# A change to a kernel

A Trainium2 kernel in raw Bass. Each change is traced through the code before it is run; then its result is given, and at the end why.

## The inputs

From the reference program:

~~~python
D_MODEL = 1024
BATCH = 1
SEQ = 512
DEPTH = 2
DEC_BATCH = 8
DEC_SEQ = 1
PAST_LEN = 2048
PAGE_SIZE = 128
PLE_DIM = 256
N_MIXERS = 2
N_A = (DEPTH + 1) // 2
N_B = DEPTH // 2
EPS = 1e-6
ML_HEADS = 4
ML_DV = D_MODEL // ML_HEADS
ML_DK = ML_DV // 2
ML_CHUNK = 64
ML_HK = ML_HEADS * ML_DK
ML_IN = 2 * ML_HK + 2 * D_MODEL + 2 * ML_HEADS
FORGET_BIAS = 3.0
SW_HEADS = 16
SW_KV_HEADS = 4
SW_HD = D_MODEL // SW_HEADS
SW_GROUP = SW_HEADS // SW_KV_HEADS
WINDOW = 128
SW_BLOCK = WINDOW
SW_IN = (SW_HEADS + 2 * SW_KV_HEADS) * SW_HD
ROPE_THETA = 10000.0
D_FF = 2816
CONV_W = 3
kernel_name = "hybrid_mlstm_swa_convffn_decode_step"
_drawn_inputs = setup_inputs
def setup_inputs(seed: int = 0) -> dict:
    key = jax.random.key(seed)
    ks = iter(jax.random.split(key, 32))
    def nrm(shape, scale=1.0):
        return jax.random.normal(next(ks), shape, jnp.float32) * scale
    nbuf = min(WINDOW, PAST_LEN)
    D = D_MODEL
    return {
        "x_prompt": nrm((BATCH, SEQ, D)),
        "x_sample": nrm((DEC_BATCH, DEC_SEQ, D)),
        "p_prompt": nrm((DEPTH, BATCH, SEQ, PLE_DIM)),
        "p_sample": nrm((DEPTH, DEC_BATCH, DEC_SEQ, PLE_DIM)),
        "state_mlstm_C": nrm((N_A, DEC_BATCH, ML_HEADS, ML_DK, ML_DV)),
        "state_mlstm_n": nrm((N_A, DEC_BATCH, ML_HEADS, ML_DK)),
        "state_mlstm_m": nrm((N_A, DEC_BATCH, ML_HEADS)),
        "cache_swa_k": nrm((N_B, DEC_BATCH, nbuf, SW_KV_HEADS, SW_HD)),
        "cache_swa_v": nrm((N_B, DEC_BATCH, nbuf, SW_KV_HEADS, SW_HD)),
        "state_conv": nrm((DEPTH, DEC_BATCH, CONV_W - 1, 2 * D_FF)),
        "g_pre_mix": 1.0 + nrm((DEPTH, D), 0.02),
        "g_post_mix": 1.0 + nrm((DEPTH, D), 0.02),
        "g_pre_ffn": 1.0 + nrm((DEPTH, D), 0.02),
        "g_post_ffn": 1.0 + nrm((DEPTH, D), 0.02),
        "g_ple": 1.0 + nrm((DEPTH, D), 0.02),
        "ml_w_in": nrm((N_A, D, ML_IN), D ** -0.5),
        "ml_b_gate": nrm((N_A, 2 * ML_HEADS), 0.1) + jnp.repeat(jnp.array([0.0, FORGET_BIAS], jnp.float32), ML_HEADS),
        "ml_w_out": nrm((N_A, D, D), D ** -0.5),
        "sw_w_in": nrm((N_B, D, SW_IN), D ** -0.5),
        "sw_sinks": nrm((N_B, SW_HEADS), 0.5),
        "sw_w_out": nrm((N_B, SW_HEADS * SW_HD, D), (SW_HEADS * SW_HD) ** -0.5),
        "ffn_w_up": nrm((DEPTH, D, 2 * D_FF), D ** -0.5),
        "ffn_conv_w": nrm((DEPTH, CONV_W, 2 * D_FF), CONV_W ** -0.5),
        "ffn_conv_b": nrm((DEPTH, 2 * D_FF), 0.02),
        "ffn_w_down": nrm((DEPTH, D_FF, D), D_FF ** -0.5),
        "ple_w_proj": nrm((DEPTH, PLE_DIM, D), PLE_DIM ** -0.5),
        "ple_w_gate": nrm((DEPTH, D, D), D ** -0.5),
    }
def setup_inputs(seed=0):
    import zlib
    import numpy as np
    out = dict(_drawn_inputs(seed))
    spreads = {}
    factors = {'g_post_ffn': 3.377, 'g_ple': 200.0, 'sw_sinks': 8.0}
    for name, (base, spread) in spreads.items():
        noise = np.random.default_rng([zlib.crc32(name.encode()), seed]).standard_normal(out[name].shape)
        drawn = base * np.exp(spread * noise) if base else spread * noise
        out[name] = __import__('jax').numpy.asarray(drawn.astype(out[name].dtype))
    for name, factor in factors.items():
        out[name] = (out[name] * factor).astype(out[name].dtype)
    return out
~~~

## The kernel

This version passes the check below. Parts that the changes do not touch are left out, as marked.

~~~python
from contextlib import ExitStack
import concourse.bass as bass
from concourse import mybir
F32 = mybir.dt.float32
F32R = mybir.dt.float32r
BF16 = mybir.dt.bfloat16
ALU = mybir.AluOpType
ACT = mybir.ActivationFunctionType
AXX = mybir.AxisListType.X
P = 128
D = 1024
KT = D // P
SEQ, DEC = 512, 8
T = SEQ + DEC
HT = T // 2
# ... lines 16 to 24 left out
PAST, WINDOW, THETA = 2048, 128, 10000.0
# ... lines 26 to 36 left out
SPLIT = 3
STAGES = [("kv", 12, KT), ("qo", 12, KT), ("mout", KT, KT),
          ("up0", UP, KT), ("down0", 2 * KT, DKH), ("pw0", 2, KT), ("ple0", KT, KT),
# ... lines 40 to 44 left out
CHUNK0, SLOT, USED, BEFORE = {}, {}, {}, {}
NRING, NEXTRA = 3, 5
SQA = 5
FIRST, BESIDE = 7, 5
# ... lines 49 to 54 stand in the diff
for _s in ORDER:
    CHUNK0[_s] = _c
    for _k in range(COUNT[_s]):
        if _s == "mout" and _k >= NRING:
# ... lines 59 to 61 left out
        elif _s[:2] == "up" and SPLIT <= _k < 2 * SPLIT:
            _slot = NRING + _k - SPLIT
# ... lines 64 to 71 left out
READ0, YREAD0, ACC0, SUM, MA0 = {}, {}, {}, {}, {}
_r = _y = _a = _n = _m = 0
for _s in ORDER:
    READ0[_s], YREAD0[_s], ACC0[_s], MA0[_s] = _r, _y, _a, _m
# ... lines 76 to 82 stand in the diff
        _m += SPLIT
    if _s == "qkv":
        _a += 1 + KT
    for _h in (0, 1) if _s in ("mout", "sout", "down0", "down1") else (0,) if _s == "qkv" else ():
        _n += 1
        SUM[_s, _h] = _n
XSET = {"kv": 0, "mout": KT, "up0": 2 * KT, "ple0": 4 * KT, "qkv": 6 * KT, "sout": 7 * KT, "up1": 7 * KT + 4 * NB + 1,
        "ple1": 9 * KT + 4 * NB + 1}
SQ0 = {"kv": 0, "up0": KT, "ple0": 3 * KT, "up1": 5 * KT, "ple1": 7 * KT}
# ... lines 92 to 94 left out
PREROOT = {(s, q): 2 * i + q + 1 for i, s in enumerate(("up0", "ple0", "up1", "ple1")) for q in range(2)}
GROUPED = {sq: n + 1 for n, sq in enumerate(sq for sq in PREROOT if sq[0][:2] != "up" or sq[1])}
POST = {"up0": "mout", "ple0": "down0", "up1": "sout", "ple1": "down1"}
# ... lines 98 to 114 left out
def build(nc, g):
    with ExitStack() as ctx:
# ... lines 117 to 152 left out
        cv = sb("cv", [P, T])
        rotated = at("rotated", [P, 2, T], sb.top)
        sq = sb("sq", [P, 2, T])
        acc = sb("acc", [P, T])
        rstd = sb("rstd", [P, T])
# ... lines 158 to 177 left out
        sg = [u[:, r, 2:2 + T] for r in range(2)] + [gate_more[:, r, :] for r in range(2)]
# ... lines 179 to 198 left out
        pwo = em("pwo", [P, KT, T])
# ... lines 200 to 278 left out
        sp = u[:, 0, 2:3 + WINDOW]
# ... lines 280 to 298 left out
        s_mm, s_read = sem("chunk_done"), sem("tile_read")
        s_eps, s_h = sem("eps_set"), sem("embedding_added")
        s_xh, s_xr, s_sq, s_squ = sem("x_high"), sem("x_ready"), sem("squared"), sem("squares_summed")
        s_acc, s_ss, s_root, s_rootp = sem("acc_done"), sem("sum_ready"), sem("root_ready"), sem("pre_root_ready")
        s_yr, s_dve, s_act = sem("y_read"), sem("dve_step"), sem("act_step")
        s_ma, s_pw, s_pwr = sem("first_half_done"), sem("p_product"), sem("p_product_read")
# ... lines 305 to 311 left out
        s_sig, s_side = sem("sigmoid_done"), sem("side_read")
        s_psq = sem("ple_square")
        s_out, s_ystored = sem("stored"), sem("y_stored")
# ... lines 315 to 338 left out
        s_spn, s_spt, s_sptr, s_spv, s_satt = (sem("sample_soft"), sem("sample_turned"), sem("sample_turn_read"),
                                              sem("sample_pv"), sem("sample_att"))
        s_rotl = sem("last_rotated")
        s_spz, s_spw, s_sprow = sem("sample_soft_zero"), sem("sample_pv_rows"), sem("sample_pv_rows_read")
# ... lines 343 to 349 stand in the diff
        def ahead(stage, k):
            while k >= COUNT[stage]:
                stage, k = ORDER[ORDER.index(stage) + 1], k - COUNT[stage]
            return stage, k
        def depth(c):
            return next(DEPTHK[s] for s in reversed(ORDER) if CHUNK0[s] <= c)
        def halves(ap):
            return ap.rearrange("p (q t) -> p q t", q=2)
        def bank(stage, c):
            if stage[:2] == "up":
                return side if c == 2 else tile[c % 2 if c < SPLIT else (c + 1) % 2]
            if stage[:4] == "down":
                return tile[(c + 1) % 2]
            if stage[:3] == "ple":
                return side if c == 2 else tile[(c + 1) % 2 if c < SPLIT else c % 2]
            if stage == "kv":
                return (tile[0], tile[1], side, sums)[c] if c < SPLIT + 1 else tile[c % 2]
            if stage == "qkv" and c == 0:
                return side
            return tile[c % 2]
# ... lines 370 to 408 left out
        HALF = KT // 2 * P
        first_weights, front_in = [g.weights["kv"][c, :, 0:HALF] for c in range(2)], g.front
        @block.sync
        def _(sp):
            sp.dma_start(h[:, 0, :], g.x[:, 0, :]).then_inc(s_x, 16)
            sp.dma_start(h[:, 1, :], g.x[:, 1, :]).then_inc(s_x_tile[0], 16)
            for k in range(2, 4):
                sp.dma_start(h[:, k, :], g.x[:, k, :]).then_inc(s_x_tile[k - 1], 16)
            for c in range(2):
                sp.dma_start(raw[c][:, HALF:2 * HALF], g.weights["kv"][c, :, HALF:2 * HALF]).then_inc(s_raw[c], 16)
            sp.dma_start(h[:, 4:6, :], g.x[:, 4:6, :]).then_inc(s_x_mid, 16)
            sp.dma_start(h[:, 6:KT, :], g.x[:, 6:KT, :]).then_inc(s_x_rest, 16)
            def load(stage, k):
                c = CHUNK0[stage] + k
                if BEFORE[c] is not None:
                    sp.wait_ge(s_mm, BEFORE[c] + 1)
                if stage == "mout" and k == NRING:
                    sp.wait_ge(s_st_t, 1)
                if stage == "mout" and k == NRING + 1:
                    for b in range(2):
                        sp.wait_ge(s_cst[b], 16 * DEC // 2)
                if stage == "mout" and k == NRING + 2:
                    sp.wait_ge(s_num, NB * NH)
                if stage == "mout" and k == NRING + 3:
# ... lines 433 to 439 stand in the diff
                    sp.wait_ge(s_pv, 4 * NB)
                    sp.wait_ge(s_out, 16 * STORED_L0)
                if stage == "sout" and k == KT - 1:
                    sp.wait_ge(s_spw, 1)
                sp.dma_start(raw[SLOT[c]][:, 0:DEPTHK[stage] * P], g.weights[stage][k]).then_inc(s_raw[SLOT[c]], 16)
            for stage in ORDER:
                for k in range(2 if stage == "kv" else 0, COUNT[stage]):
                    load(stage, k)
                    if stage == "kv" and k == 2:
                        sp.dma_start(const[:, 0:C_CAUSAL], g.const[:, 0:C_CAUSAL]).then_inc(s_const, 16)
                        sp.dma_start(const[:, C_CAUSAL:], g.const[:, C_CAUSAL:]).then_inc(s_const_rest, 16)
# ... lines 451 to 460 stand in the diff
            made = Chain(pool, s_made)
            pool.wait_ge(s_const_rest, 16)
            made.did(nc.gpsimd.memset(bandB[:], 0.0))
# ... lines 464 to 476 left out
            made.link(nc.gpsimd.tensor_tensor(partsB[:, 0, :], partsB[:, 0, :], partsB[:, 1, :], ALU.add))
            for e, column in enumerate((bandB[:, :, 0, 0, 0], bandB[:, :, 1, 1, HD])):
                made.did(nc.gpsimd.tensor_tensor(column, partsB[:, 0, :], partsB[:, 2, :], ALU.add))
            pool.wait_ge(s_mm, CHUNK0["qkv"] + 2)
# ... lines 481 to 488 left out
        def last_rotation(pool):
            pool.wait_ge(s_mm, CHUNK0["qkv"] + COUNT["qkv"])
            clear_between(soft_late)
            pool.wait_ge(s_read, READ0["qkv"] + LASTQ + 1)
# ... lines 493 to 520 left out
        def _(pool):
# ... lines 522 to 525 left out
            nc.gpsimd.memset(cv[0:32, :], 0.0).then_inc(s_rows0, 1)
# ... lines 527 to 533 left out
            for b in range(2):
                pool.wait_ge(s_mm, 3 + b)
                pool.dma_start(cring[:, b], g.c_in[b]).then_inc(s_cin[b], 16)
            pool.wait_ge(s_mm, 5)
            pool.dma_start(convw[:], g.convw[0]).then_inc(s_cw, 16)
            pool.dma_start(prev[:], g.conv_prev[0]).then_inc(s_cw, 16)
# ... lines 540 to 552 left out
            pool.wait_ge(s_vturn, 1)
            for a in range(4):
                pool.dma_start(g.v_rows.rearrange("b (i a f) -> b i a f", a=4, f=32)[:, :, a, :],
                               vturn[32 * a + 32 - DEC:32 * a + 32]).then_inc(s_vst, 16)
# ... lines 557 to 569 stand in the diff
                if b < NH:
                    pool.wait_ge(s_wcol, 1)
                    pool.wait_ge(s_turned, 1)
                    scale_keys(nc.gpsimd, b)
# ... lines 574 to 587 left out
            pool.dma_start(g.n_s, nst[:]).then_inc(s_out, 16)
            pool.dma_start(g.m_all, mout[:]).then_inc(s_out, 16)
# ... lines 590 to 602 left out
            pool.wait_ge(s_out, 16 * stored)
            pool.wait_ge(s_cps, 16)
            for layer in range(NL):
                up, down, ple = f"up{layer}", f"down{layer}", f"ple{layer}"
                if layer:
                    pool.wait_ge(s_hid, FT)
                    pool.wait_ge(s_out, 16 * stored)
                    pool.dma_start(convw[:], g.convw[layer]).then_inc(s_cw, 16)
# ... lines 611 to 616 stand in the diff
                pool.dma_start(pin[:], g.p[layer]).then_inc(s_p, 16)
                if layer == 0:
                    pool.wait_ge(s_mm, CHUNK0["ple0"] + 1 + NEXTRA)
# ... lines 620 to 624 left out
                    pool.dma_start(g.k_p, qk[:, 0:2, SEQ - WINDOW:SEQ]).then_inc(s_out, 16)
                    pool.dma_start(g.v_p, vs[:, :, SEQ - WINDOW:SEQ]).then_inc(s_out, 16)
                    pool.dma_start(g.k_s, kc[:, :, :, 1:WINDOW + 1]).then_inc(s_out, 16)
                    pool.wait_ge(s_vtr, 3)
                    pool.dma_start(g.v_s[WINDOW - 1], vnew[:]).then_inc(s_out, 16)
                    last_rotation(pool)
                    pool.wait_ge(s_ss, SUM["qkv", 0])
                    nc.gpsimd.memset(acc[:], 0.0).then_inc(s_acc, 1)
# ... lines 633 to 636 left out
            pool.wait_ge(s_out, 16 * stored)
        @block.scalar
        def _(act):
            chain = Chain(act, s_act)
            def high(stage, k):
                c = CHUNK0[stage] + k
                j, n = SLOT[c], depth(c) * P
                act.wait_ge(s_raw[j], 16 * USED[c])
                nc.scalar.activation(wH[j][:, 0:n], raw[j][:, 0:n], ACT.Copy).then_inc(s_high, 1)
# ... lines 646 to 656 left out
            def group_sums(stage, q):
                act.wait_ge(s_psum, GROUPED[stage, q])
                nc.scalar.activation(square(stage, q, 0), sums[:, q, 0:HT], ACT.Copy).then_inc(s_psumr, 1)
            def inputs(stage, k, q, layer, norm):
# ... lines 661 to 663 left out
                nc.scalar.activation(square(stage, q, k), h[:, k, tokens(q)], ACT.Square).then_inc(s_sq, 1)
            def y_unit(stage, y, c, q):
                if stage[:4] == "down":
                    if q == 0:
                        act.wait_ge(s_ma, MA0[stage] + 1)
                    else:
                        act.wait_ge(s_mm, CHUNK0[stage] + COUNT[stage])
                    src, k, acc0 = bank(stage, c)[:, q, 0:HT], c, ACC0[stage] + 1
                else:
                    if q == 0:
                        act.wait_ge(s_ma, MA0[stage] + c + 1)
                    else:
                        act.wait_ge(s_mm, CHUNK0[stage] + c + 1)
                    src, k, acc0 = unit_bank(stage, c, q), c, ACC0[stage] + 1 + KT * q
                nc.scalar.activation(y[:, k, tokens(q)], src, ACT.Copy)
                if k >= 2:
                    act.wait_ge(s_acc, acc0 + k - 1)
                nc.scalar.activation(sq[:, k % 2, tokens(q)], src, ACT.Square).then_inc(s_yr, 1)
            def first_high(c, half):
                act.wait_ge(s_raw[c] if half else s_raw0[c], 16)
                part = slice(half * HALF, (half + 1) * HALF)
                nc.scalar.activation(wH[c][:, part], raw[c][:, part], ACT.Copy).then_inc(s_high if half else s_high0, 1)
# ... lines 686 to 709 left out
            nc.scalar.activation(gpart[:], sums[:, 0, 0:HT], ACT.Copy).then_inc(s_gpart, 1)
# ... lines 711 to 755 left out
            def sigmoids(k0, k1):
                act.wait_ge(s_read, READ0["qo"] + NH + k1)
                nc.scalar.activation(kvq[:, NH + k0:NH + k1, :], kvq[:, NH + k0:NH + k1, :], ACT.Sigmoid).then_inc(s_sigo, 1)
# ... lines 759 to 782 left out
            def feed_forward(layer, mixer, y, beside):
                up, down, pw, ple = f"up{layer}", f"down{layer}", f"pw{layer}", f"ple{layer}"
                if layer:
                    act.wait_ge(s_out, 16 * STORED_L0)
# ... lines 787 to 823 left out
                def hid_high(p):
                    act.wait_ge(s_gated, FT * layer + p + 1)
                    nc.scalar.activation(touch[:], eps[:], ACT.Copy)
                    nc.scalar.activation(hidH[:, p, :], cv[:], ACT.Copy).then_inc(s_hh, 1)
                for c in range(UP):
# ... lines 829 to 838 left out
                    act.wait_ge(s_read, READ0[up] + c + 1)
# ... lines 840 to 842 left out
                for c in range(COUNT[down] - 2):
# ... lines 844 to 847 left out
                    if c % 2:
                        k = c // 2
                        act.wait_ge(s_mm, CHUNK0[down] + c + 1)
                        src = bank(down, k)[:, :, 0:HT]
                        nc.scalar.activation(halves(y_down[:, k, :]), src, ACT.Copy)
                        if k >= 2:
                            act.wait_ge(s_acc, ACC0[down] + k)
                        nc.scalar.activation(halves(sq[:, k % 2, :]), src, ACT.Square).then_inc(s_yr, 1)
                high(pw, 0)
                load_sqrt()
                def p_copy(j):
                    for q in range(2):
                        if j % 4 == 3 and q == 1:
                            act.wait_ge(s_mm, CHUNK0[pw] + j // 4 + 1)
                        else:
                            act.wait_ge(s_pw, 2 * (KT - 1) * layer + 2 * j + q + 1 - j // 4)
                        nc.scalar.activation(pwo[:, j, tokens(q)], p_bank(j)[:, q, 0:HT], ACT.Copy).then_inc(s_pwr, 1)
                def ple_input(k, q):
                    inputs(ple, k, q, layer, G_PLE)
                y_unit(down, y_down, KT - 1, 0)
                root(down, 0, cg)
                for k in range(3):
                    ple_input(k, 0)
                high(pw, 1)
                y_unit(down, y_down, KT - 1, 1)
                ple_input(3, 0)
                p_copy(0)
                root(down, 1, cg)
# ... lines 876 to 879 left out
                ple_input(6, 0)
                p_copy(3)
                ple_input(7, 0)
# ... lines 883 to 898 stand in the diff
                group_sums(ple, 1)
                high(ple, 4)
                pre_root(ple, 1)
                for c in range(5, KT):
                    high(ple, c)
                def sigmoid(c):
# ... lines 905 to 913 stand in the diff
                        nc.scalar.activation(pxH[:, c, :], h[:, c, :], ACT.Copy,
                                             scale=gains[:, layer + 1, G_PRE_MIX, c:c + 1]).then_inc(s_xh, 1)
                        if c >= 2:
                            act.wait_ge(s_acc, ACC0["qkv"] + c)
                        nc.scalar.activation(sq[:, c % 2, :], h[:, c, :], ACT.Square).then_inc(s_psq, 1)
# ... lines 919 to 922 left out
                for c in range(2, 6):
                    sigmoid(c + 1)
                    next_high(c)
                    if c == 3 and layer + 1 < NL:
                        high("qkv", 0)
                next_high(6)
                if layer + 1 < NL:
                    high("qkv", 1)
# ... lines 931 to 936 left out
            def rotate(t):
                act.wait_ge(s_read, READ0["qkv"] + t + 1)
# ... lines 939 to 1010 left out
        def _(pe):
# ... lines 1012 to 1027 left out
            def chunk(stage, k0, x, fresh=False, between=lambda k: None):
# ... lines 1029 to 1037 left out
                mm.then_inc(s_mm, 1)
            def free_after(stage, k0):
                r = READ0[stage]
                if stage == "kv":
                    if k0 == SPLIT:
                        pe.wait_ge(s_gread, 1)
                    else:
                        pe.wait_ge(s_read, r + (k0 - 3 if k0 < SPLIT + 3 else k0 - 1))
                elif stage[:2] == "up" or stage[:3] == "ple":
                    pe.wait_ge(s_read, r + (k0 - 2 if k0 < SPLIT + 2 else k0 - 1))
                elif r + k0 >= 2:
                    pe.wait_ge(s_read, r + k0 - 1)
            def square_group(stage, q, part):
                pe.wait_ge(s_sq, SQ0[stage] + KT * q + 4 * part + 4)
                if part == 0:
                    pe.wait_ge(s_root, ROOT[POST[stage], q])
                for j in range(4):
                    mm = nc.tensor.matmul(sums[32 * j:32 * j + 32, q, 0:HT], ones[:, 0:32], square(stage, q, 4 * part + j),
                                          start=(part == 0), stop=(part == 1), skip_group_check=True)
                if part:
                    mm.then_inc(s_psum, 1)
            def square_sum(stage, q):
                if (stage, q) in GROUPED:
                    pe.wait_ge(s_psumr, GROUPED[stage, q])
                else:
                    pe.wait_ge(s_root, ROOT[POST[stage], q])
# ... lines 1064 to 1071 stand in the diff
                    if stage[:4] == "down":
                        pe.wait_ge(s_rootp, PREROOT["up" + stage[4], 1])
                mm = nc.tensor.matmul(sums[:, q, 0:HT], ones, acc[:, tokens(q)], start=True, stop=whole)
                if whole:
                    mm.then_inc(s_ss, 1)
                    return
                pe.wait_ge(s_yr, YREAD0[stage] + (KT * (q + 1) if stage[:4] != "down" else KT + q))
                nc.tensor.matmul(sums[:, q, 0:HT], ones, sq[:, (KT - 1) % 2, tokens(q)], start=False, stop=True
                                 ).then_inc(s_ss, 1)
            X = (xH, xL)
            def gate_parts(k):
                for q in range(2):
                    j = 2 * (k % 2) + q
                    mm = nc.tensor.matmul(sums[32 * j:32 * j + 32, 0, 0:HT], wg[:, k, :], h[:, k, tokens(q)],
# ... lines 1086 to 1117 left out
            def first_chunk(c, k0, k1):
# ... lines 1119 to 1122 left out
                if k1 == KT:
                    mm.then_inc(s_mm, 1)
# ... lines 1125 to 1177 left out
            def scores(n):
                if n == 0:
                    pe.wait_ge(s_read, READ0["mout"] - 1)
# ... lines 1181 to 1187 left out
            def outer(n, j0, j1):
                if n == 0 and j0 == 0:
                    pe.wait_ge(s_read, READ0["mout"])
# ... lines 1191 to 1240 left out
            def first_units(stage):
                for k0, k1 in ((0, 4), (4, 6), (6, KT)):
                    for c in range(2):
# ... lines 1244 to 1249 left out
                        if k1 == KT:
                            mm.then_inc(s_ma, 1)
            def mixer_units(stage, q, between):
                for k0 in range(KT):
# ... lines 1254 to 1260 left out
                    if n >= 4:
                        pe.wait_ge(s_yr, YREAD0[stage] + n - 3)
# ... lines 1263 to 1276 left out
                    mm.then_inc(s_mm if q else s_ma, 1)
                    if q == 0:
                        between(k0)
            def first_half(stage, c, freed, between=lambda k: None):
# ... lines 1281 to 1288 left out
                mm.then_inc(s_ma, 1)
            def second_half(stage, c, k0, k1):
# ... lines 1291 to 1295 left out
                if k1 == KT:
                    mm.then_inc(s_mm, 1)
            def last_chunk(stage):
                c = CHUNK0[stage] + KT - 1
                weights_ready(c)
                for q in range(2):
                    for k in range(KT):
                        mm = half_product(c, k, X, k, q, bank(stage, KT - 1)[:, q, 0:HT], k == 0, k == KT - 1)
                    mm.then_inc(s_mm if q else s_ma, 1)
            def feed_forward(layer, mixer, beside):
                up, down, pw, ple = f"up{layer}", f"down{layer}", f"pw{layer}", f"ple{layer}"
# ... lines 1307 to 1331 left out
                for k0 in range(KT - 1):
                    for part in range(2):
                        c = d0 + 2 * k0 + part
                        if k0 == 0:
                            pe.wait_ge(s_hid, FT * layer + (part + 1) * DKH)
                        weights_ready(c)
                        if part == 0:
                            if k0 < 2:
                                pe.wait_ge(s_read, READ0[up] + UP - 1 + k0)
                            else:
                                pe.wait_ge(s_yr, YREAD0[down] + k0 - 1)
                        for k in range(DKH):
                            mm = product(c, k, hid, part * DKH + k, bank(down, k0), k == 0 and part == 0,
                                         k == DKH - 1 and part == 1)
                        mm.then_inc(s_mm, 1)
                pe.wait_ge(s_yr, YREAD0[down] + KT - 2)
                for q in range(2):
                    out = bank(down, KT - 1)[:, q, 0:HT]
                    for part in range(2):
                        c = d0 + 2 * (KT - 1) + part
                        if q == 0:
                            weights_ready(c)
# ... lines 1354 to 1360 stand in the diff
                    if q == 0:
                        mm.then_inc(s_ma, 1)
                pe.wait_ge(s_pr, layer + 1)
                for j in range(KT):
                    c, jj = CHUNK0[pw] + j // 4, j % 4
                    if jj == 0:
                        weights_ready(c)
                    for q in range(2):
                        if j >= 2:
                            pe.wait_ge(s_pwr, 2 * KT * layer + 2 * (j - 2) + q + 1)
                        for k in range(EKT):
                            mm = half_product(c, EKT * jj + k, (pH, pL), k, q, p_bank(j)[:, q, 0:HT], k == 0, k == EKT - 1)
                        mm.then_inc(s_mm if jj == 3 and q == 1 else s_pw, 1)
                    if j == 0:
                        y_sum(down, 1)
# ... lines 1376 to 1400 left out
            def turn_values():
                pe.wait_ge(s_read, READ0["qkv"] + 2)
                pe.wait_ge(s_side, KT)
# ... lines 1404 to 1411 left out
            def window_scores(gi):
                gp, n = divmod(gi, 4)
                if gi < BESIDE:
                    pe.wait_ge(s_read, READ0["qkv"] + FIRST + gi)
# ... lines 1416 to 1418 left out
                if gi == BESIDE + 1:
                    pe.wait_ge(s_read, READ0["qkv"] + LASTQ + 1)
# ... lines 1421 to 1518 left out
            def first_chunks():
                def tiles(c, k0, k1):
# ... lines 1521 to 1523 left out
                    if k1 == KT:
                        mm.then_inc(s_mm, 1)
# ... lines 1526 to 1531 left out
                pe.wait_ge(s_acc, ACC0["qkv"] + KT + 1)
# ... lines 1533 to 1586 left out
        def _(dve):
            chain = Chain(dve, s_dve)
            def low(stage, k):
                c = CHUNK0[stage] + k
                j, n = SLOT[c], depth(c) * P
                dve.wait_ge(s_high, c + 1)
                nc.vector.tensor_tensor(wL[j][:, 0:n], raw[j][:, 0:n], wH[j][:, 0:n].bitcast(F32),
                                        ALU.subtract).then_inc(s_low, 1)
# ... lines 1595 to 1600 left out
            def fold_squares(stage, q):
# ... lines 1602 to 1605 left out
                nc.vector.tensor_tensor(tiles[:, 0, :], tiles[:, 0, :], tiles[:, 1, :], ALU.add).then_inc(s_fold, 1)
# ... lines 1607 to 1612 left out
            def residual(post, pre, y, layer, g_post, g_pre):
                def step(k, q):
                    n = ADD0[post] + KT * q
                    if k < KT:
                        if n + k >= 2:
                            dve.wait_ge(s_added, n + k - 1)
                        nc.vector.scalar_tensor_tensor(
                            out=update(k), in0=y[:, k, tokens(q)], scalar=gains[:, layer, g_post, k:k + 1],
                            in1=cg[:, tokens(q)], op0=ALU.mult, op1=ALU.mult).then_inc(s_update, 1)
# ... lines 1622 to 1628 left out
            def scaled_read(stage, c, dst, rows=P, scale=1.0):
                dve.wait_ge(s_mm, CHUNK0[stage] + c + 1)
                nc.vector.scalar_tensor_tensor(out=halves(dst), in0=bank(stage, c)[0:rows, :, 0:HT], scalar=scale,
                                               in1=halves(rstd[0:rows, :]), op0=ALU.mult, op1=ALU.mult
                                               ).then_inc(s_read, 1)
                dve.wait_ge(s_read, READ0[stage] + c + 1)
            def first_read(stage, c, dst):
                dve.wait_ge(s_ma, MA0[stage] + c + 1)
                nc.vector.tensor_tensor(dst[:, tokens(0)], bank(stage, c)[:, 0, 0:HT], rstd[:, tokens(0)], ALU.mult)
            def second_read(stage, c, dst):
                dve.wait_ge(s_mm, CHUNK0[stage] + c + 1)
                nc.vector.tensor_tensor(dst[:, tokens(1)], bank(stage, c)[:, 1, 0:HT], rstd[:, tokens(1)], ALU.mult
                                        ).then_inc(s_read, 1)
                dve.wait_ge(s_read, READ0[stage] + c + 1)
            def add_unit(stage, c, q):
                dve.wait_ge(s_yr, YREAD0[stage] + KT * q + c + 1)
                dve.wait_ge(s_acc, ACC0[stage] + 1 + KT * q + c)
                nc.vector.tensor_tensor(acc[:, tokens(q)], acc[:, tokens(q)], sq[:, c % 2, tokens(q)], ALU.add
                                        ).then_inc(s_acc, 1)
            def clear_acc():
                nc.vector.memset(acc[:], 0.0).then_inc(s_acc, 1)
            def first_low(c, half):
                dve.wait_ge(s_high if half else s_high0, c + 1)
                part = slice(half * HALF, (half + 1) * HALF)
# ... lines 1653 to 1676 left out
            nc.vector.tensor_tensor(squares[:, 0, :], squares[:, 0, :], squares[:, 1, :], ALU.add).then_inc(s_sqadd, 1)
# ... lines 1678 to 1911 left out
            def feed_forward(layer, mixer, y, beside):
                up, down, pw, ple = f"up{layer}", f"down{layer}", f"pw{layer}", f"ple{layer}"
# ... lines 1914 to 1963 left out
                def conv(c):
# ... lines 1965 to 1969 left out
                    nc.vector.scalar_tensor_tensor(out=dst[:, 0:SEQ], in0=ur[:, 1:SEQ + 1], scalar=taps[:, r, 1:2],
                                                   in1=dst[:, 0:SEQ], op0=ALU.mult, op1=ALU.add).then_inc(s_c1, 1)
# ... lines 1972 to 1974 left out
                    nc.vector.scalar_tensor_tensor(out=dst[:, 0:SEQ], in0=ur[:, 0:SEQ], scalar=taps[:, r, 0:1],
                                                   in1=dst[:, 0:SEQ], op0=ALU.mult, op1=ALU.add).then_inc(s_cc, 1)
                    if r:
                        dve.wait_ge(s_silu, FT * layer + c // 2 + 1)
                        dve.wait_ge(s_cc, UP * layer + c + 1)
                        nc.vector.tensor_tensor(cv[:], cg[:], cv[:], ALU.mult).then_inc(s_gated, 1)
# ... lines 1981 to 1984 left out
                for c in range(UP):
                    read_up(c)
                    if c == 0:
                        low(up, 4)
                        low(up, 5)
                    if c > SPLIT:
                        low(*ahead(up, c + 2))
# ... lines 1992 to 1994 left out
                for c in range(COUNT[down] - 2):
                    low(down, c + 2)
# ... lines 1997 to 1999 left out
                    if c % 2:
                        k = c // 2
                        dve.wait_ge(s_yr, YREAD0[down] + k + 1)
# ... lines 2003 to 2008 stand in the diff
                    step(k, 0)
                    if k == 6:
                        low(pw, 1)
# ... lines 2012 to 2019 stand in the diff
                for c in range(2):
                    first_read(ple, c, sg[c])
                low(ple, 3)
# ... lines 2023 to 2025 left out
                low(ple, 4)
                gate_read(2)
                low(ple, 5)
# ... lines 2029 to 2031 left out
                def embed_square(c):
                    dve.wait_ge(s_psq, c + 1)
                    dve.wait_ge(s_acc, ACC0["qkv"] + c + 1)
                    nc.vector.tensor_tensor(acc[:], acc[:], sq[:, c % 2, :], ALU.add).then_inc(s_acc, 1)
                def gated_sum(c):
                    if c:
                        dve.wait_ge(s_h, KT * layer + c)
                    dve.wait_ge(s_sig, KT * layer + c + 1)
                    dve.wait_ge(s_pwr, 2 * KT * layer + 2 * c + 2)
                    nc.vector.tensor_tensor(cv[:], sg[c % 4], pwo[:, c, :], ALU.mult).then_inc(s_side, 1)
                    dve.wait_ge(s_side, KT * layer + c + 1)
                    nc.vector.tensor_tensor(h[:, c, :], h[:, c, :], cv[:], ALU.add).then_inc(s_h, 1)
                    if not last:
                        if c:
                            embed_square(c - 1)
                        dve.wait_ge(s_xh, XSET["qkv"] + c + 1)
                        nc.vector.scalar_tensor_tensor(out=pxL[:, c, :], in0=h[:, c, :],
                                                       scalar=gains[:, layer + 1, G_PRE_MIX, c:c + 1],
                                                       in1=pxH[:, c, :].bitcast(F32), op0=ALU.mult, op1=ALU.subtract
# ... lines 2051 to 2070 stand in the diff
                gated_sum(2)
                low(ple, 6)
                gate_read(4)
                gated_sum(3)
                low(ple, 7)
                gate_read(5)
                gated_sum(4)
                if not last:
                    low("qkv", 0)
# ... lines 2080 to 2084 left out
                else:
                    gate_read(7)
                    low("qkv", 1)
# ... lines 2088 to 2092 left out
            def rope_products(t):
# ... lines 2094 to 2100 left out
                nc.vector.tensor_tensor(cv[:], rotated[:, t % 2, :], sin_t[:], ALU.mult).then_inc(s_rotr, 1)
# ... lines 2102 to 2123 left out
            def sample_queries(G):
                if G == 0:
# ... lines 2126 to 2128 left out
                    nc.vector.tensor_copy(kc[:, :, :, WINDOW], qk[:, 0:2, SEQ:T].rearrange("p g b -> p b g")).then_inc(s_qp, 1)
# ... lines 2130 to 2146 left out
            def sample_normalise():
# ... lines 2148 to 2150 left out
                nc.vector.tensor_scalar(sp, sp, sst[:, 6:7], None, ALU.mult).then_inc(s_spn, 1)
                dve.wait_ge(s_spn, 1)
                nc.vector.tensor_scalar(spd, ident, sp[:, WINDOW:WINDOW + 1], None, ALU.mult).then_inc(s_spn, 1)
# ... lines 2154 to 2300 left out
def kernel(**inputs):
# ... lines 2302 to 2312 left out
    qo = seq(0, NH) + seq(2 * hk + D, KT)
# ... lines 2314 to 2324 left out
    for layer in range(NL):
# ... lines 2326 to 2392 left out
    return tuple(np.ascontiguousarray(x) for x in outputs)
~~~

## The check

Each version is built for the chip and then run in the instruction-level simulator with its race detector on. The run must end, and the outputs must be finite and agree with the reference within bounds. A version can fail by a data race, a semaphore race, a deadlock, NaN or inf, wrong values, a read of memory that it has not written, or a refusal by the build. The simulator fills memory that was never written with NaN and refuses most reads of bytes that still belong to an earlier tile.

## Change 1, to the kernel above

~~~diff
--- before.py
+++ after.py
@@ -49,6 +49,8 @@
 LASTQ = COUNT["qkv"] - 1
 MADE = 17
 BOTH = 6
+COPIES = tuple((r, min(r + 32, WINDOW - 1)) for r in range(0, WINDOW, 32))
+PIECES = (slice(0, HT), slice(HT, HT + HT // 2), slice(HT + HT // 2, T))
 QUERIED = 6
 MOUT_EXTRA = (1, 2, 0, 3, 4)
 _ring, _c, _last, _uses = 0, 0, {}, {}
@@ -76,7 +78,7 @@
     if _s in ("mout", "sout"):
         _y, _a, _m = _y + 2 * KT, _a + 2 * KT, _m + KT
     elif _s[:4] == "down":
-        _y, _a, _m = _y + KT + 1, _a + KT, _m + 1
+        _y, _a, _m = _y + KT + 1, _a + KT + 1, _m + 1
     elif _s[:2] != "pw":
         _r += COUNT[_s]
     if _s[:2] == "up" or _s[:3] == "ple":
@@ -343,7 +345,7 @@
         s_z, s_soft, s_norm, s_tu, s_tua, s_tud, s_pv = (
             sem("shift_ready"), sem("soft_exp"), sem("soft_ready"), sem("soft_turned"),
             sem("soft_read_act"), sem("soft_read_dve"), sem("pv_done"))
-        STORED_L0 = 10
+        STORED_L0 = 12
         block = ctx.enter_context(nc.Block())
         def tokens(q):
             return slice(q * HT, (q + 1) * HT)
@@ -433,7 +435,7 @@
                     sp.wait_ge(s_cps, 16)
                 if stage == "mout" and k == NRING + 4:
                     sp.wait_ge(s_afin, NH + 1)
-                    sp.wait_ge(s_out, 16 * 5)
+                    sp.wait_ge(s_out, 16 * 2)
                 if stage[:3] == "ple" and k == 1:
                     sp.wait_ge(s_mm, CHUNK0["pw" + stage[3]])
                 if stage == "sout" and k == NRING:
@@ -451,10 +453,10 @@
             for k0, k1 in ((0, 4), (4, 6), (6, 7)):
                 sp.wait_ge(s_h, KT + k1)
                 sp.dma_start(g.y[:, k0:k1, :], h[:, k0:k1, :]).then_inc(s_ystored, 16)
-            for q in range(2):
-                sp.wait_ge(s_h, 2 * KT + q)
-                sp.dma_start(g.y[:, KT - 1, tokens(q)], h[:, KT - 1, tokens(q)]).then_inc(s_ystored, 16)
-            sp.wait_ge(s_ystored, 16 * 5)
+            for i, piece in enumerate(PIECES):
+                sp.wait_ge(s_h, 2 * KT + i)
+                sp.dma_start(g.y[:, KT - 1, piece], h[:, KT - 1, piece]).then_inc(s_ystored, 16)
+            sp.wait_ge(s_ystored, 16 * 6)
         def update(k):
             return cv[:, k % 2 * HT:(k % 2 + 1) * HT]
         def band_and_sinks(pool):
@@ -557,13 +559,7 @@
             pool.wait_ge(s_vst, 16 * 4)
             for a in range(4):
                 pool.dma_start(vrows[32 * a:32 * a + DEC, :], g.v_rows).then_inc(s_vrow, 16)
-            pool.wait_ge(s_mm, CHUNK0["qo"])
-            pool.dma_start(g.conv_old, g.conv_prev[:, :, :, 1, :]).then_inc(s_out, 16)
-            for i in range(2):
-                pool.wait_ge(s_mm, CHUNK0["qo"] + 1 + i)
-                r0, r1 = i * WINDOW // 2, (i + 1) * WINDOW // 2 - i
-                pool.dma_start(g.v_s[r0:r1], g.vc_in[r0 + 1:r1 + 1]).then_inc(s_out, 16)
-            stored = 3
+            stored = 0
             for b in range(DEC):
                 pool.wait_ge(s_cnew, b + 1)
                 pool.dma_start(g.c_s[b], cring[:, b % 2]).then_inc(s_cst[b % 2], 16)
@@ -611,6 +607,13 @@
                     pool.dma_start(prev[:], g.conv_prev[layer]).then_inc(s_cw, 16)
                 pool.wait_ge(s_afin if layer == 0 else s_rope, NH + 1 if layer == 0 else 2 + KT)
                 nc.gpsimd.memset(u[:, :, 0:2], 0.0).then_inc(s_pad, 1)
+                if layer == 0:
+                    for i, (r0, r1) in enumerate(COPIES):
+                        pool.wait_ge(s_mm, CHUNK0["up0"] + 4 * i + 4)
+                        pool.dma_start(g.v_s[r0:r1], g.vc_in[r0 + 1:r1 + 1]).then_inc(s_out, 16)
+                    pool.wait_ge(s_mm, CHUNK0["up0"] + 4 * len(COPIES) + 4)
+                    pool.dma_start(g.conv_old, g.conv_prev[:, :, :, 1, :]).then_inc(s_out, 16)
+                    stored += len(COPIES) + 1
                 pool.wait_ge(s_hid, FT * (layer + 1))
                 pool.dma_start(g.newrows[layer], newrows[:]).then_inc(s_out, 16)
                 stored += 1
@@ -883,16 +886,16 @@
                 high(ple, 0)
                 p_copy(4)
                 p_copy(5)
+                high(ple, 1)
                 ple_input(0, 1)
                 group_sums(ple, 0)
-                high(ple, 1)
                 p_copy(6)
+                high(ple, 2)
                 ple_input(1, 1)
                 p_copy(7)
                 ple_input(2, 1)
                 pre_root(ple, 0)
                 ple_input(3, 1)
-                high(ple, 2)
                 for k in range(4, KT):
                     ple_input(k, 1)
                 high(ple, 3)
@@ -905,9 +908,9 @@
                     act.wait_ge(s_read, READ0[ple] + c + 1)
                     nc.scalar.activation(sg[c % 4], sg[c % 4], ACT.Sigmoid).then_inc(s_sig, 1)
                 def last_sigmoid():
-                    for q in range(2):
-                        act.wait_ge(s_read, READ0[ple] + KT + q)
-                        nc.scalar.activation(sg[3][:, tokens(q)], sg[3][:, tokens(q)], ACT.Sigmoid).then_inc(s_sig, 1)
+                    for i, piece in enumerate(PIECES):
+                        act.wait_ge(s_read, READ0[ple] + KT + i)
+                        nc.scalar.activation(sg[3][:, piece], sg[3][:, piece], ACT.Sigmoid).then_inc(s_sig, 1)
                 def next_high(c):
                     if layer + 1 < NL:
                         act.wait_ge(s_h, KT * layer + c + 1)
@@ -1064,8 +1067,8 @@
                     pe.wait_ge(s_fold, int(stage[2]) + 1)
                 nc.tensor.matmul(sums[:, q, 0:HT], ones, square(stage, q, 0), start=True, stop=True).then_inc(s_squ, 1)
             def y_sum(stage, q):
-                whole = stage[:4] != "down" and q == 0
-                n = KT - 1 if stage[:4] == "down" else 2 * KT - 1 if q else KT
+                whole = q == 0
+                n = KT if q == 0 or stage[:4] == "down" else 2 * KT - 1
                 pe.wait_ge(s_acc, ACC0[stage] + 1 + n)
                 if q == 0:
                     pe.wait_ge(s_root, ROOT[stage, 0] - 1)
@@ -1354,7 +1357,7 @@
                         for k in range(DKH):
                             mm = half_product(c, k, hid, part * DKH + k, q, out, k == 0 and part == 0,
                                               k == DKH - 1 and part == 1)
-                            if q == 1 and part == 0 and k == 3:
+                            if q == 1 and part == 0 and k == 4:
                                 y_sum(down, 0)
                         if q == 1:
                             mm.then_inc(s_mm, 1)
@@ -2003,6 +2006,10 @@
                         dve.wait_ge(s_acc, ACC0[down] + k + 1)
                         nc.vector.tensor_tensor(acc[:], acc[:], sq[:, k % 2, :], ALU.add).then_inc(s_acc, 1)
                 low(pw, 0)
+                dve.wait_ge(s_yr, YREAD0[down] + KT)
+                dve.wait_ge(s_acc, ACC0[down] + KT)
+                nc.vector.tensor_tensor(acc[:, tokens(0)], acc[:, tokens(0)], sq[:, (KT - 1) % 2, tokens(0)], ALU.add
+                                        ).then_inc(s_acc, 1)
                 step = residual(down, ple, y_down, layer, G_POST_FFN, G_PLE)
                 one_over(down, 0, cg[:, tokens(0)])
                 for k in range(KT + 2):
@@ -2012,8 +2019,8 @@
                 one_over(down, 1, cg[:, tokens(1)])
                 for k in range(KT + 2):
                     step(k, 1)
-                    if k in (1, 3, 5):
-                        low(ple, k // 2)
+                    if k in (1, 3, 4):
+                        low(ple, {1: 0, 3: 1, 4: 2}[k])
                 def gate_read(c):
                     (scaled_read if c > 1 else second_read)(ple, c, sg[c % 4])
                 pre_one_over(ple, 0)
@@ -2051,20 +2058,33 @@
                                                        ).then_inc(s_xr, 1)
                 def last_chunk():
                     n, c = KT * (layer + 1), KT - 1
+                    def read(i):
+                        piece, q = PIECES[i], int(i > 0)
+                        from0 = slice(piece.start - HT * q, piece.stop - HT * q)
+                        if i == 0:
+                            dve.wait_ge(s_ma, MA0[ple] + SPLIT + 1)
+                        if i == 1:
+                            dve.wait_ge(s_mm, CHUNK0[ple] + KT)
+                        nc.vector.tensor_tensor(sg[3][:, piece], bank(ple, c)[:, q, from0], rstd[:, piece], ALU.mult
+                                                ).then_inc(s_read, 1)
+                    def gate(i):
+                        piece = PIECES[i]
+                        dve.wait_ge(s_sig, n + i)
+                        nc.vector.tensor_tensor(cv[:, piece], sg[3][:, piece], pwo[:, c, piece], ALU.mult).then_inc(s_side, 1)
+                    def add(i):
+                        piece = PIECES[i]
+                        dve.wait_ge(s_side, n + i)
+                        nc.vector.tensor_tensor(h[:, c, piece], h[:, c, piece], cv[:, piece], ALU.add).then_inc(s_h, 1)
                     dve.wait_ge(s_h, n - 1)
-                    for q in range(2):
-                        if q == 0:
-                            dve.wait_ge(s_ma, MA0[ple] + SPLIT + 1)
-                        else:
-                            dve.wait_ge(s_mm, CHUNK0[ple] + KT)
-                        nc.vector.tensor_tensor(sg[3][:, tokens(q)], bank(ple, c)[:, q, 0:HT], rstd[:, tokens(q)], ALU.mult
-                                                ).then_inc(s_read, 1)
-                        dve.wait_ge(s_sig, n + q)
-                        nc.vector.tensor_tensor(cv[:, tokens(q)], sg[3][:, tokens(q)], pwo[:, c, tokens(q)], ALU.mult
-                                                ).then_inc(s_side, 1)
-                        dve.wait_ge(s_side, n + q)
-                        nc.vector.tensor_tensor(h[:, c, tokens(q)], h[:, c, tokens(q)], cv[:, tokens(q)], ALU.add
-                                                ).then_inc(s_h, 1)
+                    read(0)
+                    gate(0)
+                    add(0)
+                    read(1)
+                    read(2)
+                    gate(1)
+                    gate(2)
+                    add(1)
+                    add(2)
                 gated_sum(0)
                 gated_sum(1)
                 gate_read(3)
~~~

### Trace

**Step 1. The hunks in order.**
- Constants: `COPIES` and `PIECES` are added.
- `_a` for down becomes `KT + 1`, which shifts `ACC0` for every later stage.
- `STORED_L0` goes 10 to 12. The mout load wait on `s_out` goes 5 to 2.
- SP: the last y chunk is stored in three pieces, and the final wait is `16 * 6`.
- Pool: three early DRAM copies are removed (`stored = 3` to 0). Five copies are added during up0.
- ScalarE: `high(ple, 1)` and `high(ple, 2)` move earlier. The last sigmoid runs in three pieces.
- TensorE: `y_sum` is whole for every q == 0, with new n. It is issued at k == 4 instead of 3.
- VectorE: one new `acc` add in half 0, `low(ple, 2)` after step 4, and a rewritten `last_chunk`.

**Step 2. The pieces.** HT = 260 and T = 520, so `PIECES` is 0:260, 260:390, 390:520. In `read(i)`, `from0` is 0:260 at q = 0, then 0:130 and 130:260 at q = 1. The three tile all of T and stay inside 0:HT of the PSUM view. `COPIES` is (0,32), (32,64), (64,96), (96,127). The sources are rows 1 to 127, the same rows as the removed 0:64 and 64:127. Row 127 is still written only from `vnew`.

**Step 3. Does `s_out` still add up?** Stores n_s and m_all give 2, where 3 + 2 = 5 stood before, so `16 * 2` is their full total. Can a later copy fill that count? The first new copy waits `s_mm` for up0 chunk 4. Before it Pool runs `pool.wait_ge(s_out, 16 * stored)`, so both stores have already landed. Then come five copies (7), newrows of layer 0 (8), and k_p, v_p, k_s, v_s (12). This equals `STORED_L0`. The old total was 3 + 2 + 1 + 4 = 10, so the unseen lines add none. Layer 1's newrows waits `s_hid` at `FT * 2`, past the waits for 12. Every printed `s_out` wait is for everything issued so far, which meets the Trainium skill's DMA page: only full increments mean landed data.

**Step 4. Can Pool stall the others with its new waits?** The chunk waits are up0 + 4, 8, 12, 16 and the last + 20, since `4 * len(COPIES) + 4` = 20. There are 22 pairs, 44 chunks, in up0. The pad memset `s_pad` precedes the waits. The next Pool instruction waits for `s_hid` at FT, the end of up0. Nothing that up0 needs from Pool is printed behind them.

**Step 5. The removed waits on qo chunks.** They stood before the `s_cnew` loop. The key scaling there keeps `s_wcol` and `s_turned`, and the state stores keep `s_cnew`. The copies themselves touched DRAM only. The body of `scale_keys` is left out, so an accidental ordering by `s_mm` cannot be examined.

**Step 6. The acc count of down.** Increments are the clear (1), full adds k = 0..6 (8 in all), and the new half add (9). `_a` gives `KT + 1` = 9. `y_sum(down, 0)` has n = 8 and waits ACC0 + 9. `y_sum(down, 1)` also waits ACC0 + 9, then `s_yr` at YREAD0 + 9, and adds `sq[:, 1, tokens(1)]`. Half 0 thus holds eight squares in `acc`. Half 1 holds seven plus the PSUM term. For mout, q = 0 gives n = 8 and q = 1 gives 15, as before.

The new add waits `s_yr` at YREAD0 + 8. That is seven full units plus the unit (7, 0), the right producer. It also waits `s_acc` at ACC0 + 8, so its same-engine read of `acc` is ordered. `y_unit` for k = 7 waits ACC0 + 7, the add of k = 5, which freed sq slot 1. Its q = 1 write is disjoint from the new read of `tokens(0)`. Later full writes of `sq` on ScalarE follow `root(down, 0)`. That waits on the sum, and the sum waited on this add.

**Step 7. Is there a cycle?** TensorE stops in the last product at k = 4 until the VectorE add. The add stands behind `low(pw, 0)`, which needs `high(pw, 0)`. On ScalarE `high(pw, 0)` precedes `y_unit(down, y_down, KT - 1, 0)`, whose `s_yr` TensorE awaited in the old `y_sum` too. So this load was already on the path. The unit needs only `s_ma`, incremented after q = 0 ended. VectorE's loop adds through k = 6 were awaited before as well. No cycle forms. `sums` is not the bank of the open tile group, so `start=True` there clears no bits of that group.

**Step 8. The moved highs.** The order of `s_high` stays 0, 1, 2, 3. The load of ple chunk 1 waits for all down chunks. By p_copy(5) they are complete. Slot rules for ple are left out. Even in the three-slot ring, chunk 2 would wait only for pw chunk 1. Its last product j = 7 needs `s_pwr` of j = 5, and `p_copy(5)` precedes `high(ple, 2)`.

VectorE runs `low(ple, 1)` after step 3 and `low(ple, 2)` after step 4. `high(ple, 2)` precedes `ple_input(1, 1)` and needs only `group_sums(ple, 0)` and `p_copy(6)` before it. Their inputs are half-0 squares and earlier products. Nothing printed makes them depend on VectorE after step 4. Aliases of the extra slots are not printed.

**Step 9. The last chunk.** Take layer 1, n = 16. Seven ple reads have been made, then READ0 + 8, 9, 10, which match `READ0[ple] + KT + i`. Sigmoids reach 16, 17, 18 against `n + i`. `s_side` reaches 16, 17, 18 against `n + i`. `s_h` reaches 16, 17, 18 against SP's `2 * KT + i`. The y stores number 3 + 3 = 6.

Is `read(2)` unguarded? `read(1)` waited `s_mm` for the whole chunk on the same engine. `read(2)` writes 390:520 while ScalarE may rewrite 260:390, which is disjoint. Gates 1 and 2 write separate parts of `cv`, and each add waits for its own side count. The earlier reader of `cv` is closed by `dve.wait_ge(s_h, n - 1)`. `pwo` chunk 7 was copied on ScalarE ahead of the sigmoids, so `s_sig` covers it. `read(0)` waits `s_ma` and reads the q = 0 half. The two halves lie in separate banks, since 520 fp32 exceed one 512-value bank. Each new operand set has one PSUM input and an SBUF output, which is legal.

**Step 10. Weighing.** No printed line gives a fault. The riskiest new access is the half add into `acc` with TensorE reading it. It is closed by the ACC0 + 9 wait in `y_sum`, matched by the new `_a`. Leftover risk lies in unseen buffer aliases and in removed incidental ordering. The forecast is a pass.

Verdict before the run: it passes the check (chance of passing: 86 in 100).

### Result

The version passed the check. It also gave the right result on a Trainium2 chip.

## Why change 1 passed

A near version deadlocked:

~~~text
DeadlockException: Deadlock detected!
simulate(): machine quiescent with 18 timeline(s) still parked — deadlock:
  core 0 I-1014: parked on SemWait { wait: SyncWait { sync_type: semaphore, id: 111, ant_name: Some("weights_in7"), wait_mode: sem_ge_imm, wait_value: Some(16), wait_reg: None }, receive_overhead_ns: 8 }
  core 0 I-14254: parked on SemWait { wait: SyncWait { sync_type: semaphore, id: 112, ant_name: Some("weights_high"), wait_mode: sem_ge_imm, wait_value: Some(32), wait_reg: None }, receive_overhead_ns: 7 }
[cut]
~~~

From that version to this one:

~~~diff
--- before.py
+++ after.py
@@ -436,5 +436,5 @@
                 if stage == "mout" and k == NRING + 4:
                     sp.wait_ge(s_afin, NH + 1)
-                    sp.wait_ge(s_out, 16 * 5)
+                    sp.wait_ge(s_out, 16 * 2)
                 if stage[:3] == "ple" and k == 1:
                     sp.wait_ge(s_mm, CHUNK0["pw" + stage[3]])
~~~

The riskiest point is the count that gates the load of mout chunk 7. Pool no longer issues its three early copies (`stored = 0`), so before up0 `s_out` gets only the `g.n_s` and `g.m_all` stores: 2 × 16 = 32. The five moved copies wait for `s_mm` at `CHUNK0["up0"] + 4` or more, which lies after mout. SP's `sp.wait_ge(s_out, 16 * 2)` asks for exactly those 32.

The near version asked for `16 * 5` = 80. SP never issued the load, mout could not finish, `s_mm` never reached up0's chunks, and Pool never issued the copies that would have raised `s_out`. The message fits. `weights_in7` at 16 is the first fill of slot 7, likely NRING + 4 through the last entry of `MOUT_EXTRA`. `weights_high` at 32 is chunk 12 + 12 + 8, the last of mout. The message does not print SP's own wait, so that link is likely.

The deciding rule comes from the code: a wait's count must be reachable from increments that do not depend on the waiter. The count is also complete. Pool waits `16 * stored` before its first new copy, so no later copy can stand in for one of the two stores.

The trace in hindsight. The forecast was right. Step 3 decided it: `16 * 2` is the full total before up0, and later copies cannot fill it. It did not say that 80 would hang.

Step 7 is false in "The unit needs only `s_ma`": `y_unit` at k = 7 also waits `s_acc` at ACC0 + 7, as step 6 says. That is the add of k = 5, which VectorE runs in its loop before the new add, so no cycle follows.

Step 8 is false in "needs only `group_sums(ple, 0)` and `p_copy(6)` before it": `ple_input(0, 1)` also stands before `high(ple, 2)`, and its wait lines are left out.

Step 9 is false in "Each new operand set has one PSUM input": only the three reads of `bank(ple, c)` have one. The gates, the adds into `h` and the half add into `acc` work on SBUF alone, which is also legal.

Steps 5 and 8 rested on left-out lines: `scale_keys`, slot rules, aliases. The pass settles those doubts for the simulator; the chip run gave right results.

To carry over. When DMAs that increment a shared semaphore move later, recount every wait on it, on every queue, and check that the increments it needs can occur before the waiting load's own consumers run.
